# A change to a kernel

A Trainium2 kernel in raw Bass. Each change is traced through the code before it is run; then its result is given, and at the end why.

## The inputs

From the reference program:

~~~python
D_MODEL = 1024
BATCH = 1
SEQ = 256
DEPTH = 1
RET_HEADS = 4
RET_DK = 128
RET_DV = 256
RET_CHUNK = 128
ROPE_BASE = 10000.0
MOBA_HEADS = 8
MOBA_DH = 64
MOBA_BLOCK = 256
MOBA_TOPK = 3
MOBA_QBLOCK = 64
FFN_HIDDEN = ((8 * D_MODEL + 3 * 256 - 1) // (3 * 256)) * 256
RET_QK = RET_HEADS * RET_DK
RET_V = RET_HEADS * RET_DV
MOBA_W = MOBA_HEADS * MOBA_DH
IN_SPLITS = (RET_QK, RET_QK, RET_V, RET_V, MOBA_W, MOBA_W, MOBA_W, D_MODEL, D_MODEL)
IN_COLS = sum(IN_SPLITS)
RMS_EPS = 1e-6
GN_EPS = 1e-5
NEG = -1e30
DEPTH_2 = 2
N_A = DEPTH_2 // 2
N_B = DEPTH_2 - N_A
PLE_DIM = 256
FOX_HEADS = 16
FOX_HEAD_DIM = D_MODEL // FOX_HEADS
FOX_IN = 3 * D_MODEL + FOX_HEADS
FOX_GATE_BIAS = 3.0
MLA_HEADS = 16
QK_NOPE_DIM = 128
QK_ROPE_DIM = 64
V_HEAD_DIM = 128
Q_LORA_RANK = 384
KV_LORA_RANK = 256
ROPE_THETA = 10000.0
D_FF = 2816
BLOCK_Q = 128
LN_EPS = 1e-5
ALPHA = (2 * DEPTH_2) ** 0.25
BETA = (8 * DEPTH_2) ** -0.25
_drawn_inputs = setup_inputs
def setup_inputs(seed=0):
    out = dict(first_inputs(seed))
    for name, value in second_inputs(seed + 1).items():
        if name != "x":
            out[name + "_2"] = value
    return out
def setup_inputs(seed=0):
    import zlib
    import numpy as np
    out = dict(_drawn_inputs(seed))
    spreads = {}
    factors = {'norm1_w': 3.536,
     'q_norm_w': 8.0,
     'k_norm_w': 8.0,
     'norm2_w': 4.273,
     'ple_b_gate_2': 8.0,
     'fox_b_f_2': 44.36,
     'mla_q_norm_2': 8.0,
     'kv_norm_2': 8.0}
    for name, (base, spread) in spreads.items():
        noise = np.random.default_rng([zlib.crc32(name.encode()), seed]).standard_normal(out[name].shape)
        drawn = base * np.exp(spread * noise) if base else spread * noise
        out[name] = __import__('jax').numpy.asarray(drawn.astype(out[name].dtype))
    for name, factor in factors.items():
        out[name] = (out[name] * factor).astype(out[name].dtype)
    return out
~~~

## The kernel

This version passes the check below. Parts that the changes do not touch are left out, as marked.

~~~python
from contextlib import ExitStack
import math
import numpy as np
import concourse.bass as bass
from concourse import mybir
P = 128
T = 2
S = T * P
D = 1024
KD = D // P
CH = 512
RING = 3
HRING = 4
UNIT = 2048
F_HID = 2816
HB = 256
FI = F_HID // HB
# ... lines 18 to 22 left out
MLA_H, NOPE, ROPE_D, VD = 16, 128, 64, 128
# ... lines 24 to 28 left out
POOL_STAGES = ("ga1", "gb0", "gb1", "kv_down0", "kv_up", "fox_q1", "fox_k1", "fox_q2", "fox_k2", "fox_v5", "fox_q3", "fox_k3", "uq",
# ... lines 30 to 66 left out
def weight_units(w):
    units, at = [], {}
    def add(stage, kt, n, halves):
        at.setdefault(stage, []).append(len(units))
        units.append((stage, kt, n, halves))
# ... lines 72 to 79 left out
    def chunks(stage, m, k, c0, count, n=CH, per=4, first=0):
# ... lines 81 to 83 left out
    def ffn(f):
        for _ in range(3 * FI):
            add(f"ffn{f}", 0, 0, None)
# ... lines 87 to 90 left out
    chunks("ga", w_in, KD, 4608, 2)
    chunks("gb", w_in, KD, 5632, 2)
# ... lines 93 to 95 left out
    ffn(0)
    ffn(1)
# ... lines 98 to 110 left out
    ffn(2)
# ... lines 112 to 114 left out
    ffn(3)
# ... lines 116 to 131 left out
    for c in range(2):
        for k0 in (8, 12):
            dense(f"mla_ob{c}", w["mla_w_o"], k0, 4, c * CH, CH)
    ffn(4)
    dense("ple_p1", w["ple_w_proj"][1], 0, 2, 0, D)
    chunks("ple_g1", w["ple_w_gate"][1], KD, 0, 2)
    return units, at
def build(nc, dram, marks):
    found = {}
    units, unit_at = weight_units(dram)
    N_UNITS = len(units)
    slots, before = [], []
    for u, unit in enumerate(units):
        last = [max((v for v in range(u) if slots[v] == s), default=-1) for s in range(HRING)]
        late = unit[3] is None and u - unit_at[unit[0]][0] >= 5
# ... lines 147 to 153 stand in the diff
    for l in range(2):
        for n in (1, 2):
            m = dram[f"ffn{n}_w_in"][l]
            ffn_w.append((m[:, 0:F_HID], m[:, F_HID:2 * F_HID], dram[f"ffn{n}_w_out"][l]))
    with ExitStack() as ctx:
        def sb(name, cols, dt=F32):
            return ctx.enter_context(nc.sbuf_tensor(name, [P, cols], dt))
        sems = {}
        def sem(name):
            sems[name] = ctx.enter_context(nc.semaphore(name))
            return sems[name]
        w_raw = [sb(f"w_raw{s}", UNIT) for s in range(RING)]
        w_hi = [sb(f"w_hi{s}", UNIT, F32R) for s in range(HRING)]
        w_lo = [sb(f"w_lo{s}", UNIT, F32R) for s in range(HRING)]
        x = sb("x", T * D)[:, :].rearrange("p (t n) -> p t n", t=T)
# ... lines 169 to 179 left out
        gb = sb("gb", 2 * D)[:, :].rearrange("p (a n) -> p a n", a=2)
# ... lines 181 to 239 left out
        ones, gain_row = pT[0:1, 1, 0:P], gb[0:1, 1, :]
# ... lines 241 to 263 left out
        w_hi_done, w_used = sem("w_hi_done"), sem("w_used")
        w_lo_done = [sem(f"w_lo_done{s}") for s in range(RING)]
# ... lines 266 to 271 left out
        zeros_set, rope_q_loaded = sem("zeros_set"), sem("rope_q_loaded")
# ... lines 273 to 278 left out
        seen = {}
# ... lines 280 to 311 left out
        def _(sp):
# ... lines 313 to 315 left out
            def load(u):
                _, kt, n, halves = units[u]
                slot = w_raw[u % RING][:, 0:kt * n].rearrange("p (k n) -> p k n", k=kt)
                if u >= RING:
                    sp.wait_ge(w_lo_done[u % RING], u // RING)
                for (k0, k1), (n0, n1), src in halves:
                    sp.dma_start(slot[:, k0:k1, n0:n1], src).then_inc(w_loaded[u % RING], 16)
            def load_ffn(f):
                u0 = unit_at[f"ffn{f}"][0]
                gate, up, down = ffn_w[f]
                def columns(m, u_slot, need_lo, i):
                    if need_lo is not None:
                        sp.wait_ge(w_lo_done[u_slot], need_lo)
# ... lines 329 to 333 left out
                def down_rows(u_slot, need_lo, i):
                    sp.wait_ge(w_lo_done[u_slot], need_lo)
# ... lines 336 to 338 left out
                columns(gate, u0 % RING, u0 // RING, 0)
                columns(up, (u0 + 1) % RING, (u0 + 1) // RING, 0)
                with sp.Fori(1, FI) as i:
                    columns(gate, (u0 + 2) % RING, i + (u0 - 1) // RING, i)
                    columns(up, u0 % RING, i + u0 // RING, i)
                    down_rows((u0 + 1) % RING, i + (u0 + 1) // RING, i - 1)
                u = u0 + 3 * FI - 1
                down_rows(u % RING, u // RING, FI - 1)
# ... lines 347 to 350 left out
            while u < N_UNITS:
                if units[u][3] is None:
                    load_ffn(int(units[u][0][3:]))
                    u += 3 * FI
# ... lines 355 to 360 left out
            for t in range(T):
                need("sp", "norm", 9, t, 1)
                store_x(t)
            sp.wait_ge(out_stored, 16 * T)
        norm_src = [(dram["norm1_w"], None), (dram["norm2_w"], None)] + \
                   [(dram["ln_g"][l, j], dram["ln_b"][l, j]) for l in range(2) for j in range(4)]
        @block.gpsimd
        def _(pool):
            ENG["pool"] = pool
            pool.memset(eps[:, 0:1], LN_EPS).then_inc(eps_set, 1)
            pool.memset(eps[:, 1:2], RMS_EPS).then_inc(eps_set, 1)
            pool.memset(ones, 1.0).then_inc(ones_set, 1)
            pool.memset(mask[:, 0:P], 0.0).then_inc(zeros_set, 1)
            pool.wait_ge(zeros_set, 1)
            pool.memset(mkz[64:P, 0], 0.0).then_inc(zeros_set, 1)
# ... lines 376 to 383 stand in the diff
                    pool.memset(fkz[0:64, 1], 0.0).then_inc(zeros_set, 1)
                    pool.wait_ge(zeros_set, 5)
                if u in pool_units:
                    cols, s = unit[1] * unit[2] or UNIT, slots[u]
                    pool.wait_ge(w_hi_done, u + 1)
                    pool.tensor_tensor(w_lo[s][:, 0:cols], w_raw[u % RING][:, 0:cols], w_hi[s][:, 0:cols].bitcast(F32),
                                       ALU.subtract).then_inc(w_lo_done[u % RING], 1)
        def gb_count(site):
            return 16 * (site + 1) if site < 2 else 32 * site
        def site_ready(site, t, q):
            return {"ret": ("gated", q, t), "moba": ("o", "moba", MOBA_H - 1), "mix": ("ev", f"moba_out{q}", t),
                    "fox": ("o", "fox", 8 * q + 7), "raw": ("ffn_out", 0, t)}.get(site, ("norm", site, t, q))
        O_BANK = [2, 3, 2, 3, 2, 1, 0, 1]
        def q_bank(g):
            return 0 if g else 4
        FOX_FILL = {0: ("fox_q1", 0), 2: ("fox_k1", 1), 3: ("fox_q2", 2), 4: ("fox_k2", 3), 8: ("fox_q3", 2),
                    9: ("fox_k3", 3)}
        @block.tensor
        def _(pe):
# ... lines 403 to 417 left out
            class Chunk:
                def __init__(self, stage, banks, src=None, slot0=0, half=None, ready=None):
                    self.us = unit_at[stage] if half is None else [unit_at[stage][half[0]]]
                    self.name = (stage,) if half is None else (stage, half[0] * 2 + half[1])
                    self.ah, self.al = src or (xTh, xTl)
                    self.banks, self.slot0, self.half, self.ready = banks, slot0, half, ready
                    self.kts = [units[u][1] for u in self.us]
                def run(self, *which, tiles=range(T), part=None):
                    last = len(self.us) - 1
                    for t in tiles:
                        if which[0] == 0 and part != 1:
                            take(self.banks[t], ("ev", *self.name, t))
                        for w in which:
                            u, kt = self.us[w], self.kts[w]
# ... lines 432 to 434 left out
                            c0 = 0 if self.half is None else self.half[1] * CH
# ... lines 436 to 438 left out
                            js = (range(kt), range(kt // 2), range(kt // 2, kt))[0 if part is None else part + 1]
                            k0 = sum(self.kts[:w])
                            if self.ready is None:
                                if t == 0:
                                    pe.wait_ge(w_lo_done[u % RING], u // RING + 1)
# ... lines 444 to 447 left out
                            else:
# ... lines 449 to 454 left out
                                def rest_of_weights(stop):
                                    pe.wait_ge(w_lo_done[u % RING], u // RING + 1)
# ... lines 457 to 472 left out
                            if part == 0:
# ... lines 474 to 476 left out
                            if t == 1 and (self.half is None or self.half[1] == 1):
# ... lines 478 to 482 left out
            def chunk(stage, banks, src=None, slot0=0, half=None, ready=None):
                c = Chunk(stage, banks, src, slot0, half, ready)
                c.run(*range(len(c.us)))
            def tile_steps(stage, banks, **kw):
                c = Chunk(stage, banks, **kw)
                def early():
                    c.run(0, tiles=(0,))
                    c.run(1, tiles=(0,), part=0)
                return [early, lambda: c.run(1, tiles=(0,), part=1), lambda: c.run(0, 1, tiles=(1,))]
            def unit_steps(stage, banks, **kw):
                c = Chunk(stage, banks, **kw)
                return [(lambda w=w: c.run(w)) for w in range(len(c.us))]
# ... lines 495 to 506 left out
            def ffn(f, site, src=None, mid=None):
                u0 = unit_at[f"ffn{f}"][0]
                g0 = f * FI
                assert 3 * FI == len(unit_at[f"ffn{f}"])
                def wide(u, split, b):
                    pe.wait_ge(w_lo_done[u % RING], split)
# ... lines 513 to 521 left out
                def last_up(u, split):
                    pe.wait_ge(w_lo_done[u % RING], split)
# ... lines 524 to 529 left out
                def first(b, t, ks=range(KD)):
                    u = u0 + b
# ... lines 532 to 537 left out
                    def rest_of_weights(stop):
                        pe.wait_ge(w_lo_done[u % RING], u // RING + 1)
# ... lines 540 to 559 left out
                def down(u, split, hh, hl, first, last, tiles=range(T)):
                    if tiles[0] == 0:
                        pe.wait_ge(w_lo_done[u % RING], split)
# ... lines 563 to 579 left out
                if src is None:
# ... lines 581 to 588 left out
                sums0 = f * (FI - 1) - 1
                ups0 = f * (FI - 2) - 1
                def step(i, first=False, last=False):
# ... lines 592 to 595 left out
                    wide(u0 + 5, i + ((u0 - 1) // RING + 1), 0)
# ... lines 597 to 600 left out
                    if last:
                        last_up(u0 + 6, i + (u0 // RING + 1))
                    else:
                        wide(u0 + 6, i + (u0 // RING + 1), 2)
# ... lines 605 to 608 left out
                    if not isinstance(i, int) or i < FI - 1:
                        down(u0 + 7, i + ((u0 + 1) // RING + 1), hTh, hTl, first, False)
# ... lines 611 to 613 left out
                with pe.Fori(2, FI - 1) as i:
                    step(i)
                step(FI - 1, last=True)
                u = u0 + 3 * FI - 2
                for t in range(T):
                    down(u, u // RING + 1, hTh, hTl, False, False, (t,))
                    if t == 0:
                        pe.wait_ge(hT_lo, g0 + FI)
                    down(u + 1, (u + 1) // RING + 1, hLh, hLl, False, True, (t,))
                note(("ffn_full", f, 1, 1), "w_used", u + 2)
            def attention(name, heads, qk, v, dv, fill):
                def scores(h):
                    take(4 + h % 2, ("soft", name, h))
                    b = bank[4 + h % 2]
                    for t in range(T):
# ... lines 629 to 631 left out
                        for j, (a, b_, n) in enumerate(terms):
                            mm = pe.matmul(out if n is None else out.rearrange("p (a n) -> p a n", a=n), a, b_,
# ... lines 634 to 647 left out
                for s in range(heads + 2):
# ... lines 649 to 654 left out
                    for work in fill.get(s, ()):
# ... lines 656 to 705 left out
            ga0, ga1, gb0, gb1 = (unit_steps(f"{n}{c}", ((2, 3), (0, 1))[c]) for n in ("ga", "gb") for c in range(2))
            ga0[0]()
# ... lines 708 to 712 left out
            attention("moba", MOBA_H, lambda h, t: [(mqT[:, h // 2, tok(t)], mkz[:, h % 2, h // 2, 0:(t + 1) * P], None)],
                      lambda h, t: mv[:, t, h * MOBA_DH:(h + 1) * MOBA_DH], MOBA_DH,
                      {0: [ga0[1]], 1: [ga1[0]], 2: [ga1[1]], 3: [gb0[0]], 4: [gb0[1], lambda: to_xT("ret", ro, (0,))],
                       6: [lambda: to_xT("ret", ro, (1,), b0=2)], 8: [gb1[0]], 9: [gb1[1]]})
# ... lines 717 to 732 left out
            ffn(0, 1, normed)
            for l in range(2):
# ... lines 735 to 743 left out
                ffn(1 + 2 * l, ("raw", 5)[l], (x, None)[l], turn_ckv if l else None)
                def kv(c):
                    u = unit_at["kv_up"][c]
                    pe.wait_ge(w_lo_done[u % RING], u // RING + 1)
# ... lines 748 to 773 left out
                if l == 0:
                    v4[1]()
                    v4[2]()
                    u = unit_at["fox_f"][0]
                    take(4, ("fz",))
                    pe.wait_ge(w_lo_done[u % RING], u // RING + 1)
# ... lines 780 to 786 left out
                    def turned(stage, b):
                        u = unit_at[stage][0]
                        take(b, ("fT", stage))
                        pe.wait_ge(w_lo_done[u % RING], u // RING + 1)
# ... lines 791 to 816 left out
                    fill = {s: [lambda a=a: turned(*a)] for s, a in FOX_FILL.items()}
                    fill |= {5: [v5[0]], 6: [v5[1]], 11: [lambda: to_xT("fox", fo, (0,), b0=2)],
                             15: [lambda: need_xT("fox", (0,)), o0[0]], 16: [o1[0]]}
                    attention("fox", FOX_H, fox_qk, fox_v, FOX_DH, fill)
# ... lines 821 to 827 left out
                else:
# ... lines 829 to 839 left out
                    def uq(g):
                        u = unit_at["uq"][g]
                        pe.wait_ge(w_lo_done[u % RING], u // RING + 1)
# ... lines 843 to 875 left out
                    fill = {s: [] for s in range(MLA_H + 2)}
                    for g in range(7):
                        fill[2 * g + 4].append(lambda g=g: turn_o(g))
                    for g in range(2, 8):
                        fill[2 * g - 3].append(lambda g=g: uq(g))
                    oa = [unit_steps(f"mla_oa{c}", (2, 3)) for c in range(2)]
                    fill[13] += [lambda: [need("pe", "oT", g) for g in range(4)], oa[0][0]]
                    fill[15].append(oa[0][1])
                    fill[16].append(oa[1][0])
                    fill[17].append(oa[1][1])
                    attention("mla", MLA_H, mla_qk, lambda h, t: vv[:, t, h * VD:(h + 1) * VD], VD, fill)
# ... lines 887 to 899 left out
                ffn(2 + 2 * l, 3 + 4 * l, x)
# ... lines 901 to 915 left out
                    kv_down[1]()
                    kv_down[2]()
        @block.scalar
        def _(act):
            ENG["act"] = act
            split = [0]
            def split_to(n):
                while split[0] < min(n, N_UNITS):
                    u = split[0]
                    cols = units[u][1] * units[u][2] or UNIT
                    act.wait_ge(w_loaded[u % RING], 32 * (u // RING + 1))
                    if before[u] >= 0:
                        act.wait_ge(w_used, before[u] + 1)
                    nc.scalar.activation(w_hi[slots[u]][:, 0:cols], w_raw[u % RING][:, 0:cols], ACT.Copy)\
                        .then_inc(w_hi_done, 1)
# ... lines 931 to 937 stand in the diff
                for t in tiles:
                    for q in qs_:
                        need("act", "T", site, t, q)
                        b = b0 + t * len(qs_) + q - qs_[0]
                        go(("xTh", site, t, q), xTh[:, slot0 + 4 * q:slot0 + 4 * q + 4, t * P:(t + 1) * P],
                           bank[b].rearrange("p (k n) -> p k n", k=4), scale=scale)
            def load_norm(site):
                if site:
                    need("act", "norm", site - 1, 1, 1)
                g, b = norm_src[site]
                act.dma_start(gb[:, 0, :], bcast_rows(g, D)).then_inc(gb_loaded, 16)
                if b is not None:
                    act.dma_start(gb[:, 1, :], bcast_rows(b, D)).then_inc(gb_loaded, 16)
            def root_table():
                go((), unused, eps[:, 0:1], ACT.Sqrt)
            def squares_sum(site, t, rms):
                if site == 0:
                    act.wait_ge(x_loaded[t], 16)
                else:
                    need("act", *(("sum", site, t) if rms else ("mean", site, t)))
                act.wait_ge(act_done, counts["act_done"])
                go((), squares, x[:, t], ACT.Square, bias=0.0 if rms else neg_mean[:, t:t + 1],
                   accum_out=sq_sum[:, t:t + 1])
            def root(site, t, rms):
                act.wait_ge(act_done, counts["act_done"])
                e = 1 if rms else 0
                go(("std", site, t), std[:, t:t + 1], sq_sum[:, t:t + 1], ACT.Sqrt, bias=eps[:, e:e + 1], scale=1.0 / D)
            def norm_and_turn(site, rms=False, first=None, early=None, filler=None, between=None, b0=0):
                squares_sum(site, 0, rms)
                root(site, 0, rms)
                if first is not None:
                    first()
                if early is not None:
                    split_to(early)
                if filler is not None:
                    filler()
                if site < 9:
                    xT_evac(site, b0=b0, tiles=(0,))
                squares_sum(site, 1, rms)
                root(site, 1, rms)
                if site < 9:
                    if between is not None:
                        between()
                    xT_evac(site, b0=b0, tiles=(1,))
            def load_p(l):
                act.dma_start(pin, dram["p"][l].rearrange("(t p) n -> p t n", p=P)).then_inc(p_loaded, 16)
            def ffn(f, mid=None):
                u0 = unit_at[f"ffn{f}"][0]
                g0 = f * FI
# ... lines 987 to 990 left out
                sums0 = f * (FI - 1)
# ... lines 992 to 994 left out
                def crosses(b, used, dst, copied):
                    act.wait_ge(w_used, used)
                    nc.scalar.activation(dst.rearrange("p (m n) -> p m n", m=2), low[:, b:b + 2, S:], ACT.Copy)\
                        .then_inc(copied, 1)
                def gate_tanh(i):
                    act.wait_ge(g_summed, i + sums0)
                    nc.scalar.activation(tanh[:, 0], g_sum, ACT.Tanh, scale=0.5).then_inc(tanh_done, 1)
                def hT_round(i, used, dst):
                    act.wait_ge(hid_done, i + (g0 + 1))
                    if used is not None:
                        act.wait_ge(w_used, used)
                    nc.scalar.activation(dst, hid, ACT.Copy).then_inc(hT_hi, 1)
                def step(i, last=False):
                    split_unit(u0 + 7, i * 32 + 32 * ((u0 + 4) // RING), i * 3 + (u0 - 1))
                    crosses(0, i * 3 + u0, g_sum, g_copied)
# ... lines 1010 to 1017 stand in the diff
                    split_unit(u0 + 9, i * 32 + 32 * ((u0 + 6) // RING), i * 3 + (u0 + 1))
                    hT_round(i, i * 3 + (u0 + 2), hTh)
                split_to(u0 + 4)
                first_tanh(u0 + 1)
                if mid:
                    mid()
                need("act", "hT0f", f)
                nc.scalar.activation(hTh, bank[5].rearrange("p (k n) -> p k n", k=2), ACT.Copy).then_inc(hT_hi, 1)
# ... lines 1026 to 1034 stand in the diff
                    s = 2 * (h % 4)
                    for t in range(T):
                        c = slice(0, P) if t == 0 else slice(P, 3 * P)
                        go(("exp", name, h) if t else (), pr[:, h % 2, c], pr[:, h % 2, c], ACT.Exp,
                           bias=negmax[:, s + t:s + t + 1], scale=-1.0, accum_out=psum_e[:, s + t:s + t + 1])
                def turned(h):
                    need("act", "PT", name, h)
                    go(("pT", name, h), pT[:, h % 2], bank[6][:, 0:3 * P])
                for s in range(heads + 3):
                    for work in fill.get(s - 1, ()):
                        work()
                    if s < heads:
                        exps(s)
                    if 1 <= s <= heads:
                        turned(s - 1)
            def keep_keys(label, kz, j, cols, src):
# ... lines 1051 to 1061 left out
            norm_and_turn(0, rms=True, early=1, between=lambda: split_to(2), b0=4)
            split_to(3)
# ... lines 1064 to 1098 left out
            keep_ro(2)
            gate("rg0", (2, 3), lambda t: tanh[:, t])
            keep_ro(3)
            gate("rg1", (0, 1), lambda t: squares[:, t * CH:(t + 1) * CH])
            for i in range(2):
                for t in range(T):
                    need("act", "qkTf", "mnorm", i, t)
                    src = bank[4 + 2 * i + t].rearrange("p (k n) -> p k n", k=4)
                    if i:
                        keep_keys(("qkT", "mnorm", i, t), mkz, slice(0, 4), slice(t * P, (t + 1) * P), src)
                    else:
                        go(("qkT", "mnorm", i, t), mqT[:, :, t * P:(t + 1) * P], src)
            def keep_gate(n, c):
                stage, dst = f"{n}{c}", {"ga": sga, "gb": sgb}[n]
                ahead(stage)
# ... lines 1114 to 1135 stand in the diff
            for l in range(2):
                if l == 0:
                    split_to(unit_at["ffn1"][0] + 2)
                    xT_evac("raw", b0=4)
                    act.dma_start(fsel_raw[0:FOX_K], dram["sel"].rearrange("p (h n) -> p h n", h=FOX_H))\
                        .then_inc(aux_loaded, 16)
                if l == 1:
                    ahead("kv_down0")
                    for t in range(T):
                        need("act", "full", "kv_down0", t)
                        go(("kvsq", t), squares[:, t * CH:t * CH + KVL], bank[4 + t][:, 0:KVL], ACT.Square,
                           accum_out=stats[:, t:t + 1])
                def keep_ckv():
                    for t in range(T):
                        need("act", "ckvTf", t)
# ... lines 1151 to 1153 left out
                ffn(1 + 2 * l, keep_ckv if l else None)
# ... lines 1155 to 1163 left out
                if l == 0:
                    norm_and_turn(2, early=split[0] + 1, b0=4)
                else:
                    norm_and_turn(6, early=split[0] + 1, filler=lambda: keep_kv(0), between=lambda: keep_kv(1), b0=4)
                load_norm(3 + 4 * l)
                if l == 0:
                    act.wait_ge(aux_loaded, 16)
                    go(("fsel",), xTh[0:FOX_K, 8:16], fsel_raw[0:FOX_K].rearrange("p (k a) n -> p k (a n)", a=2))
                    def keep_fv(c, b):
                        ahead(f"fox_v{c}")
                        copy_chunk(f"fox_v{c}", (b, b + 1), lambda t: fv[:, t, (c - 4) * CH:(c - 3) * CH])
                    keep_fv(4, 2)
# ... lines 1176 to 1182 left out
                    def keep_turned(stage, b):
                        ahead(stage)
                        need("act", "full", stage)
                        j = 2 * int(stage[-1])
                        src = bank[b].rearrange("p (k n) -> p k n", k=2)
                        if stage[4] == "k":
                            keep_keys(("fT", stage), fkz, slice(j, j + 2), slice(0, S), src)
                        else:
                            go(("fT", stage), fqT[:, j:j + 2, :], src)
                    keep_turned("fox_q0", 0)
                    go((), cTh[0:FOX_K, 0:2, :], x[0:FOX_K, 0, 0:2 * S].rearrange("p (a n) -> p a n", a=2), scale=0.0)
                    need("act", "cumf")
                    act.wait_ge(act_done, counts["act_done"])
                    go(("cumh",), cTh[0:FOX_H, 0, :], fg[:, 1])
                    go(("ncumh",), cTh[0:FOX_H, 1, :], fg[:, 1], scale=-1.0)
# ... lines 1198 to 1204 stand in the diff
                    xT_evac("fox", (1,), b0=4)
                    split_to(unit_at["ffn2"][0] + 1)
                else:
                    act.dma_start(norm_c[:, 0:QL], bcast_rows(dram["q_norm"], QL)).then_inc(aux_loaded, 16)
                    ahead("dq0")
                    for t in range(T):
                        need("act", "full", "dq0", t)
                        go(("cqsq", t), squares[:, t * CH:t * CH + QL], bank[4 + t][:, 0:QL], ACT.Square,
                           accum_out=stats[:, t:t + 1])
                    keep_kv(2)
                    for t in range(T):
                        need("act", "cqTf", t)
                        go(("cqTh", t), cqTh[:, :, t * P:(t + 1) * P],
                           bank[6 + t][:, 0:3 * P].rearrange("p (k n) -> p k n", k=3))
                    def keep_q(g):
                        need("act", "qnf", g)
                        if g >= 2:
                            need("act", "S", "mla", 2 * g - 3)
                        go(("qn", g), qT[:, g % 2, 0:2, :], bank[q_bank(g)].rearrange("p (k n) -> p k n", k=2))
                    def keep_oT(g):
                        need("act", "oTf", g)
                        go(("oTh", g), xTh[:, 2 * g:2 * g + 2, :], bank[O_BANK[g]].rearrange("p (k n) -> p k n", k=2))
                    ahead("uq", 0)
                    keep_q(0)
                    keep_kv(3)
                    ahead("uq", 1)
                    keep_q(1)
                    fill = {s: [] for s in range(MLA_H + 2)}
                    for g in range(7):
                        fill[2 * g + 4].append(lambda g=g: keep_oT(g))
# ... lines 1235 to 1247 stand in the diff
                ffn(2 + 2 * l)
                act.dma_start(pb, bcast_rows(dram["ple_b"][l], D)).then_inc(aux_loaded, 16)
                if l == 0:
                    load_p(1)
                def keep_ple_p(c):
                    if c == 1:
                        ahead(f"ple_p{l}")
                    for t in range(T):
                        need("act", "full", f"ple_p{l}", c, t)
                        go(("ev", f"ple_p{l}", c, t), pp[:, t, c * CH:(c + 1) * CH], bank[4 + 2 * c + t], scale=0.5)
                norm_and_turn(4 + 4 * l, early=unit_at[f"ple_p{l}"][0] + 3,
                              between=lambda: [keep_ple_p(c) for c in range(2)])
                load_norm(5 + 4 * l)
                def ptanh(c, t):
                    need("act", "pz", l, c, t)
# ... lines 1263 to 1270 left out
                last = unit_at[f"ple_g{l}1"][1]
                split_to(last + 2)
                ptanh(1, 0)
                root_table()
                norm_and_turn(5 + 4 * l, first=last_tanh, early=last + 3)
                if l == 0:
                    act.dma_start(rope_q, dram["rope_q"].rearrange("p (a n) -> p a n", a=2)).then_inc(rope_q_loaded, 16)
                    load_norm(6)
                    act.dma_start(norm_c[:, 0:KVL], bcast_rows(dram["kv_norm"], KVL)).then_inc(aux_loaded, 16)
        @block.vector
        def _(dve):
            ENG["dve"] = dve
            split = [0]
            def split_to(n):
                while split[0] < min(n, N_UNITS):
                    u = split[0]
                    if u not in pool_units:
                        dve.wait_ge(w_hi_done, u + 1)
                        lo(u, units[u][1] * units[u][2] or UNIT)
                    split[0] += 1
            def lo(u, cols=UNIT):
                s = slots[u]
                nc.vector.tensor_tensor(w_lo[s][:, 0:cols], w_raw[u % RING][:, 0:cols], w_hi[s][:, 0:cols].bitcast(F32),
# ... lines 1294 to 1300 stand in the diff
                dve.wait_ge(dve_done, counts["dve_done"])
            def rsqrt(n, label=()):
                v, y, a, b = (r[:, 0:n] for r in (rs_v, rs_y, rs_a, rs_b))
                settle()
                did(nc.vector.tensor_scalar(a.bitcast(I32), v.bitcast(I32), 1, None, ALU.logical_shift_right))
                settle()
                did(nc.vector.tensor_scalar(y.bitcast(I32), a.bitcast(I32), -1.0, float(0x5F3759DF), ALU.mult, ALU.add))
                for step in range(3):
                    settle()
                    did(nc.vector.tensor_tensor(a, y, y, ALU.mult))
                    settle()
                    did(nc.vector.scalar_tensor_tensor(out=b, in0=a, scalar=-0.5, in1=v, op0=ALU.mult, op1=ALU.mult))
                    settle()
                    did(nc.vector.scalar_tensor_tensor(out=y, in0=b, scalar=1.5, in1=y, op0=ALU.add, op1=ALU.mult),
                        *(label if step == 2 else ()))
                settle()
            def xT_evac(site, qs_=(0, 1), slot0=0, b0=0, scale=None, tiles=range(T)):
                for t in tiles:
                    for q in qs_:
# ... lines 1320 to 1323 left out
                        if scale is None:
# ... lines 1325 to 1335 left out
            def norm_and_turn(site, finish, rms=False, b0=0, middle=None, late=None):
                tmp = pp if site in (5, 9) else None
                def mean(t):
                    if rms:
# ... lines 1340 to 1354 left out
                    for q in range(2):
                        did(nc.vector.scalar_tensor_tensor(out=part(t, q), in0=x[:, t, q * CH:(q + 1) * CH],
                                                           scalar=neg_mean[:, t:t + 1], in1=gb[:, 0, q * CH:(q + 1) * CH],
                                                           op0=ALU.add, op1=ALU.mult))
                def part(t, q):
                    return tanh[:, q] if tmp is None else tmp[:, t, q * CH:(q + 1) * CH]
                def inverse(t):
# ... lines 1362 to 1365 left out
                    elif rms and t == 0:
                        dve.wait_ge(gb_loaded, gb_count(site))
                    settle()
                def apply(t, q):
                    cols = slice(q * CH, (q + 1) * CH)
                    if rms:
                        gain = gb[:, 0, cols] if site else bank[2 + q]
# ... lines 1373 to 1375 left out
                    else:
                        did(nc.vector.scalar_tensor_tensor(out=x[:, t, cols], in0=part(t, q), scalar=rstd[:, t:t + 1],
                                                           in1=gb[:, 1, cols], op0=ALU.mult, op1=ALU.add),
# ... lines 1379 to 1384 left out
                if middle is not None:
# ... lines 1386 to 1394 left out
                if late is not None:
# ... lines 1396 to 1398 left out
            def ffn(f, alpha, mid=None):
                u0 = unit_at[f"ffn{f}"][0]
                g0 = f * FI
                half = 0.5 if f == 0 else 0.25
                sums0 = f * (FI - 1)
                ups0 = f * (FI - 2)
# ... lines 1405 to 1420 left out
                def step(i, last=False):
                    dve.wait_ge(hT_lo, i + g0)
                    dve.wait_ge(w_hi_done, i * 3 + (u0 + 2))
                    lo(u0 + 7)
                    add_crosses(i + sums0, 0, g_sum, g_copied, g_summed)
                    dve.wait_ge(w_hi_done, i * 3 + (u0 + 3))
                    lo(u0 + 8)
                    hidden(i, g_sum)
                    if last:
                        dve.wait_ge(w_used, i * 3 + (u0 + 1))
# ... lines 1431 to 1438 left out
                    dve.wait_ge(w_hi_done, i * 3 + (u0 + 4))
                    lo(u0 + 9)
                    hT_rest(i, hTh, hTl)
                split_to(u0 + 3)
# ... lines 1443 to 1445 left out
                dve.wait_ge(w_used, u0 + 2)
# ... lines 1447 to 1449 left out
                split_to(u0 + 4)
# ... lines 1451 to 1453 left out
                with dve.Fori(1, FI - 1) as i:
                    step(i)
                step(FI - 1, True)
                split[0] = u0 + 3 * FI
                split_to(u0 + 3 * FI + 1)
# ... lines 1459 to 1463 left out
            def attention(name, heads, out, dv, fill):
# ... lines 1465 to 1487 left out
                for s in range(heads + 3):
                    if s < heads:
                        soft(s)
                    for work in fill.get(s - 1, ()):
# ... lines 1492 to 1495 left out
            def x_tile(t):
                if t:
                    split_to(1)
                dve.wait_ge(x_loaded[t], 16)
            norm_and_turn(0, x_tile, rms=True, b0=4, late=lambda: split_to(2))
            split_to(3)
# ... lines 1502 to 1577 left out
            did(nc.vector.tensor_scalar(rs_v[:, 0:8], mv_[:, 0:8, 1], GN_EPS, None, ALU.add))
            rsqrt(8)
            need("dve", "ro", RET_H - 1)
            for h in range(RET_H):
                for t in range(T):
                    r = ro[:, t, h * RET_DV:(h + 1) * RET_DV]
                    did(nc.vector.tensor_scalar(r, r, mv_[:, 2 * h + t, 0:1], rs_y[:, 2 * h + t:2 * h + t + 1],
                                                ALU.subtract, ALU.mult))
            settle()
            for n in range(2):
                if n:
                    ahead("rg1")
                    for t in range(T):
                        times_gate(1, t)
                    settle()
                for t in range(T):
# ... lines 1594 to 1601 stand in the diff
            attention("moba", MOBA_H, lambda h, t: mo[:, t, h * MOBA_DH:(h + 1) * MOBA_DH], MOBA_DH,
                      fill)
            ahead("ret_out0")
            xT_evac("moba", (0,), b0=4)
            for n in range(2):
                ahead(f"ret_out{n}")
                for t in range(T):
                    need("dve", "full", f"ret_out{n}", t)
                    m = sga[:, t, n * CH:(n + 1) * CH]
                    did(nc.vector.scalar_tensor_tensor(out=m, in0=m, scalar=1.0, in1=bank[2 - 2 * n + t],
                                                       op0=ALU.add, op1=ALU.mult), "ev", f"ret_out{n}", t)
            for n in range(2):
                ahead(f"moba_out{n}")
                for t in range(T):
                    need("dve", "full", f"moba_out{n}", t)
                    c = slice(n * CH, (n + 1) * CH)
                    did(nc.vector.scalar_tensor_tensor(out=sgb[:, t, c], in0=sgb[:, t, c], scalar=1.0,
                                                       in1=bank[2 * n + t], op0=ALU.add, op1=ALU.mult))
                    settle()
                    did(nc.vector.tensor_tensor(sga[:, t, c], sga[:, t, c], sgb[:, t, c], ALU.add),
                        "ev", f"moba_out{n}", t)
                xT_evac("mix", (n,), slot0=8, b0=4 + 2 * n, scale=0.5)
# ... lines 1624 to 1630 stand in the diff
                add(t, n, alpha, bank[banks[t]], "ev", f"{stage}{n}", t)
            ahead("w_o0")
            norm_and_turn(1, update("w_o", 1.0), rms=True, b0=4)
            finish = ffn(0, 1.0)
            for t in range(T):
                finish(t)
            for l in range(2):
                if l == 0:
                    xT_evac("raw", b0=4)
                if l == 1:
                    ahead("kv_down0")
                    for t in range(T):
                        need("dve", "kvsq", t)
                    did(nc.vector.tensor_scalar(rs_v[:, 0:T], stats[:, 0:T], 1.0 / KVL, RMS_EPS, ALU.mult, ALU.add))
                    rsqrt(T)
                    dve.wait_ge(aux_loaded, 48)
# ... lines 1647 to 1671 left out
                add_half = ffn(1 + 2 * l, ALPHA, ckv_rest if l else None)
                def finish_half(t):
                    add_half(t)
                    if l and t:
                        split_to(unit_at["dq0"][0] + 1)
                norm_and_turn(2 + 4 * l, finish_half, b0=4)
                if l == 0:
# ... lines 1679 to 1697 left out
                    uo = unit_at["fox_o0"][0]
                    attention("fox", FOX_H, lambda h, t: fo[:, t, h * FOX_DH:(h + 1) * FOX_DH], FOX_DH,
                              {10: [lambda: split_to(uo + 1)], 11: [lambda: split_to(uo + 2)],
                               12: [lambda: xT_evac("fox", (0,), b0=2)], 15: [lambda: split_to(uo + 3)],
                               16: [lambda: split_to(uo + 4)]})
                    xT_evac("fox", (1,), b0=4)
                    split_to(unit_at["ffn2"][0] + 1)
                    finish = update("fox_o", ALPHA)
                else:
# ... lines 1707 to 1742 left out
                    fill = {s: [] for s in range(MLA_H + 2)}
                    for g in range(7):
                        fill[2 * g + 4].append(lambda g=g: rest_oT(g))
                    for g in range(2, 8):
                        fill[2 * g - 3].append(lambda g=g: turn_rope(g))
                    fill[15] += [lambda t=t: add_chunk("mla_oa", 0, t, (2, 3), ALPHA) for t in range(T)]
                    fill[16].append(lambda: ahead("mla_oa1", 0))
                    fill[17] += [lambda t=t: add_chunk("mla_oa", 1, t, (2, 3), ALPHA) for t in range(T)]
                    fill[17].append(lambda: ahead("mla_oa1"))
                    attention("mla", MLA_H, lambda h, t: mlo[:, (h // 2) % 2, t, (h % 2) * VD:(h % 2 + 1) * VD], VD, fill)
# ... lines 1753 to 1755 left out
                norm_and_turn(3 + 4 * l, finish, b0=4)
# ... lines 1757 to 1759 left out
                add_ffn = ffn(2 + 2 * l, ALPHA)
                def finish_ffn(t):
                    if t:
                        split_to(unit_at[f"ple_p{l}"][0] + 2)
                    add_ffn(t)
                norm_and_turn(4 + 4 * l, finish_ffn)
# ... lines 1766 to 1787 left out
                split_to(unit_at[f"ple_g{l}1"][1] + 2)
                ple_gate(1, 0)
                norm_and_turn(5 + 4 * l, lambda t: ple_add(1, t), middle=lambda: ple_gate(1, 1))
    return found
def kernel(**inputs):
# ... lines 1793 to 1813 left out
    def program(marks):
        nc = bacc.Bacc("TRN2", target_bir_lowering=False, num_devices=1, dynamic_dma_scratch_size=1024)
        dram = {n[3:]: nc.dram_tensor(n, v.shape, mybir.dt.from_np(v.dtype), kind="ExternalInput").ap()
                for n, v in arrays.items()}
        dram["out"] = nc.dram_tensor("out_x", (S, D), F32, kind="ExternalOutput").ap()
# ... lines 1819 to 1824 left out
~~~

## The check

Each version is built for the chip and then run in the instruction-level simulator with its race detector on. The run must end, and the outputs must be finite and agree with the reference within bounds. A version can fail by a data race, a semaphore race, a deadlock, NaN or inf, wrong values, a read of memory that it has not written, or a refusal by the build. The simulator fills memory that was never written with NaN and refuses most reads of bytes that still belong to an earlier tile. The race detector takes semaphore waits and drains, with what follows from them, as order. Queue order serves between TensorE's matmuls and transposes, except in the row-tile case below; on another engine it does not order a compute instruction's write after an earlier compute instruction's read, whatever the distance. It also counts as data races, when nothing orders them, two engines on one PSUM bank and 32-partition quadrant, reads included; two matmuls from different row tiles of one tiling mode into one bank and quadrant; and two Pool instructions in which different Q7 cores both read or both write the same 16 partitions, the cores being counted from each operand's start partition. A wait on an engine's compute instruction covers its earlier compute instructions. Most reads of SBUF or PSUM bytes last written under another tensor's name are refused, padding included.

## Change 1, to the kernel above

~~~diff
--- before.py
+++ after.py
@@ -147,7 +147,7 @@
         slots.append(slots[u - 3] if late else min(range(HRING), key=lambda s: last[s]))
         before.append(last[slots[u]])
     pool_units = {u for u, unit in enumerate(units) if unit[0] in POOL_STAGES}
-    pool_units |= {unit_at[f"ffn{f}"][0] + 1 for f in (1, 3)}
+    pool_units |= {unit_at[f"ffn{f}"][0] + 1 for f in range(5)}
     pool_units |= {unit_at[stage][i] for stage, i in (("rg0", 1), ("moba_out1", 0), ("fox_v4", 1),
                                                       ("ple_g00", 1), ("ple_g10", 1))}
     ffn_w = [(dram["w_ffn_gate"], dram["w_ffn_up"], dram["w_ffn_down"])]
@@ -376,8 +376,9 @@
             pool.wait_ge(zeros_set, 2)
             pool.memset(mkz[0:64, 1], 0.0).then_inc(zeros_set, 1)
             for u, unit in enumerate(units):
-                if u == unit_at["ffn1"][0]:
+                if u == unit_at["ffn1"][0] + 2:
                     need("pool", "ffn_out", 0, 1)
+                    pool.wait_ge(w_lo_done[(u - 1) % RING], (u - 1) // RING + 1)
                     pool.wait_ge(zeros_set, 3)
                     pool.memset(fkz[64:P, 0], 0.0).then_inc(zeros_set, 1)
                     pool.wait_ge(zeros_set, 4)
@@ -931,7 +932,7 @@
                     split[0] += 1
             def ahead(stage, part=None):
                 us = unit_at[stage]
-                split_to((us[-1] if part is None else us[part]) + HRING)
+                split_to((us[-1] if part is None else us[part]) + RING)
             def go(label, out, in_, func=ACT.Copy, **kw):
                 nc.scalar.activation(out, in_, func, **kw).then_inc(act_done, mark("act_done", *label))
             def xT_evac(site, qs_=(0, 1), slot0=0, b0=0, scale=1.0, tiles=range(T)):
@@ -1010,8 +1011,6 @@
                     split_unit(u0 + 8, i * 32 + 32 * ((u0 + 5) // RING), i * 3 + u0)
                     gate_tanh(i)
                     if last:
-                        split[0] = u0 + 3 * FI
-                        split_to(u0 + 3 * FI + 1)
                         hT_round(i, None, hLh)
                         return
                     crosses(2, i * 3 + (u0 + 1), u_sum, u_copied)
@@ -1026,9 +1025,10 @@
                 with act.Fori(1, FI - 1) as i:
                     step(i)
                 step(FI - 1, True)
-                split_to(u0 + 3 * FI + 2)
                 if f:
                     root_table()
+                split[0] = u0 + 3 * FI
+                split_to(u0 + 3 * FI + 1)
             def attention(name, heads, fill):
                 def exps(h):
                     need("act", "soft", name, h)
@@ -1114,22 +1114,22 @@
                 for t in range(T):
                     need("act", "full", stage, t)
                     go(("ev", stage, t), dst[:, t, c * CH:(c + 1) * CH], bank[(2 - 2 * c) + t], ACT.Tanh, scale=0.5)
-            split_to(unit_at["ga0"][0] + HRING)
+            split_to(unit_at["ga0"][0] + RING)
             attention("moba", MOBA_H,
-                      {0: [lambda: keep_gate("ga", 0)], 1: [lambda: split_to(unit_at["ga1"][0] + HRING)],
-                       2: [lambda: keep_gate("ga", 1)], 3: [lambda: split_to(unit_at["gb0"][0] + HRING)],
+                      {0: [lambda: keep_gate("ga", 0)], 1: [lambda: split_to(unit_at["ga1"][0] + RING)],
+                       2: [lambda: keep_gate("ga", 1)], 3: [lambda: split_to(unit_at["gb0"][0] + RING)],
                        4: [lambda: keep_gate("gb", 0), lambda: xT_evac("ret", (0,), slot0=8)],
                        6: [lambda: xT_evac("ret", (1,), slot0=8, b0=2)],
-                       8: [lambda: split_to(unit_at["gb1"][0] + HRING)], 9: [lambda: keep_gate("gb", 1)]})
+                       8: [lambda: split_to(unit_at["gb1"][0] + RING)], 9: [lambda: keep_gate("gb", 1)]})
             ahead("ret_out0")
             xT_evac("moba", (0,), b0=4)
             for stage in ("ret_out1", "moba_out0", "moba_out1"):
                 ahead(stage)
             xT_evac("mix", (0,), slot0=8, b0=4, scale=0.5)
             xT_evac("mix", (1,), slot0=8, b0=6, scale=0.5)
-            split_to(unit_at["ffn0"][0] + 2)
+            split_to(unit_at["ffn0"][0] + 1)
             root_table()
-            norm_and_turn(1, rms=True, b0=4)
+            norm_and_turn(1, rms=True, early=unit_at["ffn0"][0] + 2, b0=4)
             load_norm(2)
             load_p(0)
             ffn(0)
@@ -1198,7 +1198,7 @@
                     keep_turned("fox_k0", 1)
                     u5, uo = unit_at["fox_v5"][0], unit_at["fox_o0"][0]
                     fill = {s: [lambda a=a: keep_turned(*a)] for s, a in FOX_FILL.items()}
-                    fill |= {5: [lambda: split_to(u5 + HRING)], 6: [lambda: keep_fv(5, 0)],
+                    fill |= {5: [lambda: split_to(u5 + RING)], 6: [lambda: keep_fv(5, 0)],
                              11: [lambda: xT_evac("fox", (0,), b0=2)], 15: [lambda: split_to(uo + 3)],
                              16: [lambda: split_to(uo + 4)]}
                     attention("fox", FOX_H, fill)
@@ -1235,13 +1235,13 @@
                     for g in range(2, 8):
                         fill[2 * g - 3] += [lambda g=g: ahead("uq", g), lambda g=g: keep_q(g)]
                     for s, (c, k) in zip((13, 15, 16, 17), ((0, 0), (0, 1), (1, 0), (1, 1))):
-                        fill[s].append(lambda c=c, k=k: split_to(unit_at[f"mla_oa{c}"][k] + HRING))
+                        fill[s].append(lambda c=c, k=k: split_to(unit_at[f"mla_oa{c}"][k] + RING))
                     attention("mla", MLA_H, fill)
                     keep_oT(7)
                     ahead("mla_ob0")
-                split_to(unit_at[f"ffn{2 + 2 * l}"][0] + 2)
+                split_to(unit_at[f"ffn{2 + 2 * l}"][0] + 1)
                 root_table()
-                norm_and_turn(3 + 4 * l, b0=4)
+                norm_and_turn(3 + 4 * l, early=unit_at[f"ffn{2 + 2 * l}"][0] + 2, b0=4)
                 load_norm(4 + 4 * l)
                 need("act", "pTf", l)
                 go(("pTh", l), cTh[:, 0:2, :], bank[3].rearrange("p (k n) -> p k n", k=2))
@@ -1294,7 +1294,7 @@
                                         ALU.subtract).then_inc(w_lo_done[u % RING], 1)
             def ahead(stage, part=None):
                 us = unit_at[stage]
-                split_to((us[-1] if part is None else us[part]) + HRING)
+                split_to((us[-1] if part is None else us[part]) + RING)
             def did(ins, *label):
                 ins.then_inc(dve_done, mark("dve_done", *label))
             def settle():
@@ -1594,8 +1594,8 @@
                     c = slice(n * CH, (n + 1) * CH)
                     did(nc.vector.scalar_tensor_tensor(out=ro[:, t, c], in0=gated(n, t), scalar=0.5, in1=ro[:, t, c],
                                                        op0=ALU.mult, op1=ALU.mult), "gated", n, t)
-            split_to(unit_at["ga0"][0] + HRING)
-            fill = {s: [lambda u=u: split_to(u + HRING)] for s, u in
+            split_to(unit_at["ga0"][0] + RING)
+            fill = {s: [lambda u=u: split_to(u + RING)] for s, u in
                     zip((0, 1, 2, 3, 4, 8, 9), [*unit_at["ga0"], *unit_at["ga1"], *unit_at["gb0"], *unit_at["gb1"]][1:])}
             fill[5] = [lambda: xT_evac("ret", (0,), slot0=8)]
             fill[6] = [lambda: xT_evac("ret", (1,), slot0=8, b0=2)]
@@ -1624,7 +1624,7 @@
             def update(stage, alpha, banks=(0, 1)):
                 for t in range(T):
                     add_chunk(stage, 0, t, banks, alpha)
-                split_to(unit_at[f"{stage}1"][-1] + 3)
+                split_to(unit_at[f"{stage}1"][-1] + 2)
                 return lambda t: add_chunk(stage, 1, t, (2, 3), alpha)
             def add_chunk(stage, n, t, banks, alpha):
                 need("dve", "full", f"{stage}{n}", t)
~~~

### Trace

1. Hunks in order.
 - `pool_units` gains unit u0+1 of ffn0, ffn2 and ffn4.
 - The Pool `fkz` memsets move from ffn1[0] to ffn1[0]+2, with a new wait on `w_lo_done`.
 - ScalarE `ahead` goes from +4 to +3.
 - ScalarE `ffn` loses the split of unit u0+33 inside the last step. It also loses `split_to(u0 + 3 * FI + 2)`, and gains `split_to(u0 + 3 * FI + 1)` at the end.
 - The ScalarE moba fill uses `RING`. The split before norm 1 goes to ffn0+1, with `early` at ffn0+2.
 - The ScalarE fox and mla fills use `RING`. The splits before norms 3 and 7 change in the same way.
 - VectorE `ahead` and its moba fill use `RING`. `update` goes from +3 to +2.

2. Pool units. Unit u0+1 of ffn0 is now subtracted by Pool, and VectorE's `split_to` skips it. Can both engines do it, or neither? VectorE's Fori begins at i=1 with `w_hi_done >= 3+u0+2`, which is unit u0+4, so u0+1 belongs only to the prefix. Pool waits `w_hi_done >= u+1`, and ScalarE's split has waited `w_used` for the slot before that. Pool writes and reads SBUF only. The next increment of the same `w_lo_done` slot is for u0+4. Its load waits `(u0+4)//RING`, which is Pool's increment, so the two cannot swap. This place holds.

3. Moved memsets. At u = ffn1[0]+2, Pool has just issued the subtract of ffn1[0]+1. The Trainium skill's GPSIMD page says consecutive Pool instructions are no barrier between Q7 cores. The new wait on `w_lo_done[(u - 1) % RING]` at `(u - 1)//RING + 1` names exactly that subtract. `need("pool", "ffn_out", 0, 1)` still precedes the memsets. Could this starve ffn1's second unit? No, it is now served before that wait.

4. Moba fills. ScalarE first splits to ga0[0]+3, so ga0[0], ga0[1] and ga1[0] are ready. Fill 0 adds ga1[1], fill 1 gb0[0], fill 2 gb0[1], fill 3 gb1[0] and fill 4 gb1[1]. TensorE takes ga0[1], ga1[0], ga1[1], gb0[0] and gb0[1] at s=0..4, then gb1 at 8 and 9. ScalarE runs fill s-1 at step s, so each unit is split by the time TensorE reaches it. VectorE's fill targets are the same. No cycle shows here.

5. End of ScalarE `ffn`, with FI = 11. The prefix is u0..u0+3, and step i takes u0+1+3i onward. At i=10 it takes u0+31 and u0+32, 33 units in all. The old code then split u0+33 and u0+34. The new code splits only u0+33 and leaves `split[0] = u0+34`. Each caller that relied on the second unit must be followed.

6. After ffn0, `split_to(unit_at["ffn1"][0] + 2)` is absolute and covers u0+33 and u0+34 if ffn1 follows at once, as `ffn(0)` and `ffn(1)` do. Good.

7. After ffn2 and ffn4, `early=unit_at[f"ple_p{l}"][0] + 3` is absolute. VectorE's `finish_ffn(1)` splits to ple_p[0]+2 and needs w_hi of ple_p[0]+1. ScalarE now splits that unit after `squares_sum(site, 0)`, which needs mean 0. Whether mean 0 precedes `finish(1)` on VectorE stands in left-out lines 1379 to 1384. This stays open and carries no weight.

8. Before ffn0, ffn2 and ffn4, `update` splits VectorE to stage1[-1]+2, which is ffn[0]+1 if the stage ends next to the ffn. ScalarE has split ffn[0] before the norm and ffn[0]+1 in `early`. Pool needs the latter. These move together and agree.

9. After ffn1 and ffn3, `early=split[0] + 1` is relative, and the diff does not touch it. Old: split[0] = u0+35, early = u0+36, so u0+33, u0+34 and u0+35 were all split before tile 1 of the norm. New: split[0] = u0+34, early = u0+35, so `early` covers only u0+33 and u0+34.

10. At l=1, which units must be split before ScalarE leaves `norm_and_turn(6, ...)`? Three are named.
 - `filler=lambda: keep_kv(0)` takes TensorE's product of kv_up[0], because `kv(c)` waits `w_lo_done` of `unit_at["kv_up"][c]`.
 - `between=lambda: keep_kv(1)` takes that of kv_up[1].
 - VectorE's `finish_half(1)` does `split_to(unit_at["dq0"][0] + 1)`, which waits `w_hi_done >= dq0[0]+1` unless dq0[0] is a Pool unit.

11. Where do they lie? Unit order after ffn3 is left out (lines 112 to 116). If all three follow ffn3, they are distinct indices from u0+33 up, so the highest is at least u0+35. The passing code's early of u0+36 covers exactly three units, which fits kv_up[0], kv_up[1], dq0[0] at u0+33, u0+34, u0+35. Putting dq0[0] earlier does not help, as kv_up[1] then sits at u0+35 or later and `keep_kv(1)` lacks its weights.

12. Follow the likely order. ScalarE finishes ffn3 with w_hi_done at u0+34, does the tile 0 statistics, and early brings it to u0+35. It does keep_kv(0), evacuates xT tile 0 and reaches `squares_sum(6, 1)`, which is `need("act", "mean", 6, 1)`. VectorE, in `finish_half(1)`, performs `add_half(1)` and then waits `w_hi_done >= u0+36` for dq0[0]. The mean of tile 1 needs the finished x, so it follows that call in VectorE's queue. The ScalarE split of dq0[0] comes only at `ahead("dq0")`, after the whole norm. Each engine waits for the other. The Trainium skill's PSUM page gives both queues as strict FIFO, so neither can pass its wait.

13. Escape: the tail of `POOL_STAGES` is left out. If dq0 were in it, VectorE's line would only move a counter. The explicit call, placed exactly where w_hi of the third unit used to be available, suggests real VectorE work. The l=0 use has no such VectorE split (`if l and t`).

14. Weighing. The Pool additions and the shorter look-ahead hold where printed. The relative `early` lost one unit, and with it the weight split that VectorE awaits before the mean of tile 1 at site 6. This stop would occur on every schedule, and no printed line suggests an earlier failure. The expected failure is a deadlock; the unseen unit order and Pool list are the remaining doubt.

Verdict before the run: it deadlocks (chance of passing: 14 in 100).

### Result

The version passed the check.

## Why change 1 passed

A near version failed with a data race:

~~~text
RaceCondition: Serialization hazard (Pool instruction with Q7 core 4 writing SBUF partitions 64-79 then Pool instruction with Q7 core 0 writing SBUF partitions 64-79): the earlier instruction is Pool instruction #21 and engine Pool is only synchronized with Pool instructions through #20 when the current instruction issues; two Q7 cores both reading, or both writing, the same 16 SBUF partitions at the same time can corrupt data and hang the Pool engine (seen on trn2 hardware). Make the Pool engine wait for the earlier instruction's completion before it issues the current one.
Earlier instruction:
[cut]
~~~

From that version to this one:

~~~diff
--- before.py
+++ after.py
@@ -379,4 +379,5 @@
                 if u == unit_at["ffn1"][0] + 2:
                     need("pool", "ffn_out", 0, 1)
+                    pool.wait_ge(w_lo_done[(u - 1) % RING], (u - 1) // RING + 1)
                     pool.wait_ge(zeros_set, 3)
                     pool.memset(fkz[64:P, 0], 0.0).then_inc(zeros_set, 1)
~~~

The riskiest place is Pool's zeroing of `fkz`, now placed at `unit_at["ffn1"][0] + 2`, right behind the subtract of ffn1's second unit. That unit was already in `pool_units`. The subtract writes `w_lo[s]` from partition 0, so Q7 core 4 writes partitions 64-79. `pool.memset(fkz[64:P, 0], 0.0)` starts at partition 64, so core 0 writes partitions 64-79. The check's rule and the message forbid that overlap without a completion wait, although the buffers differ.

`zeros_set` reaching 3 proves the earlier `mask` and `mkz` memsets, not this subtract. `need("pool", "ffn_out", 0, 1)` concerns ffn0, not this subtract. The added `pool.wait_ge(w_lo_done[(u - 1) % RING], (u - 1) // RING + 1)` names it exactly: unit u-1 is the increment numbered (u-1)//RING + 1 on its semaphore.

The near version lacks only that line. Its message has core 4, then core 0, on partitions 64-79, with Pool synchronized only through #20 while #21 is pending. Likely #21 is that subtract and the later instruction is the first `fkz` memset.

In the kernel before the change, the memsets preceded this subtract. Likely `ffn_out` of ffn0 covered older subtracts through TensorE's weight waits. The `zeros_set` wait for 4 keeps the first `fkz` memset and the next subtract apart.

On a chip. No chip run of this version is shown, and a pass in the simulator leaves that open.

The trace in hindsight. Steps 11 to 14 went wrong. Step 11 also gave the wrong lines: `ffn(3)` stands after left-out lines 112 to 114, and the unit order behind it is in left-out lines 116 to 131. It assumed "all three follow ffn3" and that only `early` could split the third unit. Step 12 then stated that the split of dq0[0] "comes only at `ahead("dq0")`", treating `keep_kv(0)` as free of splits. No printed line establishes the unit order, the body of `keep_kv` or Pool's full stage list. The printed helpers warned against the assumption: `keep_gate`, `keep_fv` and `keep_turned` each call `ahead(...)` first. `filler()` also runs before `squares_sum(site, 1, rms)`, so a split inside it could release VectorE. Which of these avoids the stop is not shown, but the passing run refutes step 14's "on every schedule". Step 13 named one escape and discounted it on the placement of a call.

The loss of one unit from the relative `early` in step 9 is real and stands in the passing version, harmlessly in this run. Step 3 found the deciding wait, but cited the cross-core stale-read rule. It did not count cores from partitions 0 and 64, which gives the write-write overlap on 64-79.

To carry over. When Pool instructions are reordered, count Q7 cores from each operand's start partition and, where different cores both read or both write the same 16 partitions, check that a wait or an explicit drain covers the earlier Pool instruction, even where the buffers differ. A shorter look-ahead supports a deadlock forecast only if the printed lines exclude another split before the wait.
